# A change to a kernel

A Trainium2 kernel in raw Bass. Each change is traced through the code before it is run; then its result is given, and at the end why.

## The inputs

From the reference program:

~~~python
D_MODEL = 1024
BATCH = 1
SEQ = 1024
DEPTH = 2
GRID_W = 64
CTX_LEN = 256
HEAD_DIM = 64
GROUP_HEADS = 4
GROUP_WIDTH = GROUP_HEADS * HEAD_DIM
N_MIXERS = 4
MIX_WIDTH = N_MIXERS * GROUP_WIDTH
KV_HEADS = 2
KV_GROUPS = GROUP_HEADS // KV_HEADS
KV_WIDTH = KV_HEADS * HEAD_DIM
GDN_CONV = 3
GDN_CHUNK = 64
HGRN_CHUNK = 16
Q_BLOCK = 128
WINDOW = 128
ROPE_THETA = 10000.0
D_FF = 2816
FFN_CONV = 3
N_MOD = 6
EPS = 1e-6
NEG = -1e30
F32 = jnp.float32
IN_SIZES = (
    3 * GROUP_WIDTH,
    GROUP_WIDTH,
    2 * GROUP_HEADS,
    2 * GROUP_HEADS,
    GROUP_WIDTH,
    2 * KV_WIDTH,
    GROUP_WIDTH,
    2 * KV_WIDTH,
    GROUP_WIDTH,
    2 * GROUP_WIDTH,
    GROUP_WIDTH,
    GROUP_WIDTH,
)
IN_WIDTH = sum(IN_SIZES)
kernel_name = 'hybrid_parallel_heads_dit_block'
_drawn_inputs = setup_inputs
def setup_inputs(seed: int = 0) -> dict:
    key = jax.random.key(seed)
    ks = jax.random.split(key, 25)
    def normal(k, shape, scale):
        return jax.random.normal(k, shape, F32) * scale
    def gain(k, shape):
        return 1.0 + 0.05 * jax.random.normal(k, shape, F32)
    dt = jnp.exp(jax.random.uniform(ks[14], (DEPTH, 2, GROUP_HEADS), F32, math.log(1e-3), math.log(1e-1)))
    return {
        'x': normal(ks[0], (BATCH, SEQ, D_MODEL), 1.0),
        'c': normal(ks[1], (BATCH, D_MODEL), 1.0),
        'ctx': normal(ks[2], (BATCH, CTX_LEN, D_MODEL), 1.0),
        'c_ctx': normal(ks[3], (D_MODEL,), 1.0),
        'ada_w': normal(ks[4], (DEPTH, D_MODEL, N_MOD * D_MODEL), D_MODEL ** -0.5),
        'ada_b': normal(ks[5], (DEPTH, N_MOD * D_MODEL), 0.02),
        'norm_pre_mix': gain(ks[6], (DEPTH, D_MODEL)),
        'norm_post_mix': gain(ks[7], (DEPTH, D_MODEL)),
        'norm_pre_ffn': gain(ks[8], (DEPTH, D_MODEL)),
        'norm_post_ffn': gain(ks[9], (DEPTH, D_MODEL)),
        'w_in': normal(ks[10], (DEPTH, D_MODEL, IN_WIDTH), D_MODEL ** -0.5),
        'w_out': normal(ks[11], (DEPTH, MIX_WIDTH, D_MODEL), MIX_WIDTH ** -0.5),
        'gdn_conv_w': normal(ks[12], (DEPTH, GDN_CONV, 3 * GROUP_WIDTH), GDN_CONV ** -0.5),
        'gdn_a_log': jnp.log(jax.random.uniform(ks[13], (DEPTH, 2, GROUP_HEADS), F32, 1.0, 16.0)),
        'gdn_dt_bias': dt + jnp.log(-jnp.expm1(-dt)),
        'gdn_norm': gain(ks[15], (DEPTH, HEAD_DIM)),
        'attn_q_norm': gain(ks[16], (DEPTH, HEAD_DIM)),
        'attn_k_norm': gain(ks[17], (DEPTH, HEAD_DIM)),
        'swa_sink': normal(ks[18], (DEPTH, GROUP_HEADS), 0.5),
        'hgrn_lb_raw': normal(ks[19], (DEPTH, 2, GROUP_WIDTH), 0.5),
        'hgrn_norm': gain(ks[20], (DEPTH, HEAD_DIM)),
        'ffn_w_up': normal(ks[21], (DEPTH, D_MODEL, 2 * D_FF), D_MODEL ** -0.5),
        'ffn_conv_w': normal(ks[22], (DEPTH, FFN_CONV, 2 * D_FF), FFN_CONV ** -0.5),
        'ffn_conv_b': normal(ks[23], (DEPTH, 2 * D_FF), 0.02),
        'ffn_w_down': normal(ks[24], (DEPTH, D_FF, D_MODEL), D_FF ** -0.5),
    }
def setup_inputs(seed=0):
    import zlib
    import numpy as np
    out = dict(_drawn_inputs(seed))
    spreads = {}
    factors = {'gdn_norm': 2.953,
     'attn_q_norm': 8.0,
     'attn_k_norm': 8.0,
     'swa_sink': 59.076,
     'hgrn_lb_raw': 7.213,
     'hgrn_norm': 2.904,
     'ffn_conv_b': 4.096}
    for name, (base, spread) in spreads.items():
        noise = np.random.default_rng([zlib.crc32(name.encode()), seed]).standard_normal(out[name].shape)
        drawn = base * np.exp(spread * noise) if base else spread * noise
        out[name] = jnp.asarray(drawn.astype(out[name].dtype))
    for name, factor in factors.items():
        out[name] = (out[name] * factor).astype(out[name].dtype)
    return out
~~~

## The kernel

This version passes the check below. Parts that the changes do not touch are left out, as marked.

~~~python
from contextlib import ExitStack
import numpy as np
import concourse.bass as bass
from concourse import mybir
ALU = mybir.AluOpType
ACT = mybir.ActivationFunctionType
F32 = mybir.dt.float32
F32R = mybir.dt.float32r
U32 = mybir.dt.uint32
BF16 = mybir.dt.bfloat16
AX_X = mybir.AxisListType.X
P = 128
D_MODEL = 1024
SEQ = 1024
CTX = 256
T = SEQ + CTX
DEPTH = 2
HD = 64
H = 4
KD = D_MODEL // P
# ... lines 21 to 23 left out
FG = 2
# ... lines 25 to 38 left out
V_GCONV = V_POST_FFN + KD
# ... lines 40 to 48 left out
V_SINK = V_LB + DEPTH * 4
# ... lines 50 to 53 left out
N_BLOCKS = ITEM_START[1] + N_IN * ITEM[1]
C_IDENT = 0
C_ONES = C_IDENT + P
# ... lines 57 to 70 left out
SEGS = ((0, 512), (512, 512), (1024, 256))
# ... lines 72 to 104 left out
class Chip:
    def __init__(self, nc):
        self.nc = nc
        self.count = 0
        self.marks = []
        self.lent = {}
    def phase(self):
        self.count += 1
        self.lent = {}
        return ExitStack()
    def sb(self, stack, name, shape, dt=F32, side=None):
        return stack.enter_context(self.nc.sbuf_tensor(f"{name}_{self.count}", shape, dt, side=side))
# ... lines 117 to 120 left out
    def banks(self, stack, name, n):
        return stack.enter_context(self.nc.psum_tensor(f"{name}_{self.count}", [P, n * 512], F32))
    def sem(self, stack, name):
        return stack.enter_context(self.nc.semaphore(f"{name}_{self.count}"))
    def sems(self, stack, name, n):
        return [self.sem(stack, f"{name}{i}") for i in range(n)]
    def mark(self, name):
        if name not in self.lent:
            if len(self.lent) == len(self.marks):
                self.marks.append(Mark(self.sem(self.whole, f"mark{len(self.marks)}")))
            self.lent[name] = self.marks[len(self.lent)]
        return self.lent[name]
    def const(self, col, n=P):
        if col < N_BASE:
            return self.consts[:, col:col + n]
        return self.mix[:, col - N_BASE:col - N_BASE + n]
# ... lines 137 to 144 left out
        self.sem, self.base = sem, 0
    def at(self, n):
        return self.base + n
def load_phase(k, a):
    with k.phase() as st:
        own_a, vecs_dve, diff_act, own_v = (k.sem(st, s) for s in ("own_a", "vecs_dve", "diff_act", "own_v"))
        vecs_in, x_in = k.sem(st, "vecs_in"), k.sem(st, "x_in")
        with k.nc.Block() as block:
            @block.sync
            def _(sp):
                sp.dma_start(k.all_vecs[:, :, :], a["vecs"]).then_inc(vecs_in, 16)
                sp.dma_start(k.consts[:, :], a["consts"][:, 0:N_BASE]).then_inc(x_in, 16)
                sp.dma_start(k.ada_b[:, :], a["ada_b"]).then_inc(x_in, 16)
                sp.dma_start(k.cond[:, :, :], a["cond_cols"]).then_inc(x_in, 16)
                for t in range(2):
                    sp.dma_start(k.xT[:, t, :], a["xT"][:, t, :]).then_inc(k.x_tiles[t].sem, 16)
                sp.wait_ge(x_in, 48)
                sp.sem_inc(x_in, -48)
            @block.scalar
            def _(act):
# ... lines 165 to 167 left out
                for l in range(DEPTH):
                    act.activation(k.all_sink[:, l], k.all_vecs[:, l, V_SINK:V_SINK + H], ACT.Copy,
                                   scale=-float(HD ** 0.5))
# ... lines 171 to 183 left out
            def _(dve):
                dve.memset(k.eps[:, :], EPS)
                dve.memset(k.all_lb[:, 0, 0:4], 0.0)
                dve.memset(k.all_lb[:, 0, 4:8], 1.0).then_inc(own_v, 1)
                dve.wait_ge(own_v, 1)
                dve.sem_inc(own_v, -1)
                dve.wait_ge(vecs_dve, 1)
                dve.sem_inc(vecs_dve, -1)
                dve.tensor_tensor(k.all_lb[:, 1, 0:4], k.all_vecs[:, 1, V_LB + 4:V_LB + 8],
                                  k.all_vecs[:, 1, V_LB:V_LB + 4], ALU.subtract).then_inc(own_v, 1)
                dve.wait_ge(own_v, 1)
                dve.sem_inc(own_v, -1)
                dve.sem_inc(diff_act, 1)
# ... lines 197 to 218 left out
def token_parts(n):
    return [(0, SEQ, 0)] + ([(SEQ, n, 1)] if n > SEQ else [])
def row_factor(k, act, own, out, sums, width):
    act.activation(out, sums, ACT.Ln, scale=1.0 / width, bias=k.eps[:, 0:1]).then_inc(own, 1)
    act.wait_ge(own, 1)
    act.sem_inc(own, -1)
    act.activation(out, out, ACT.Exp, scale=-0.5).then_inc(own, 1)
    act.wait_ge(own, 1)
    act.sem_inc(own, -1)
class Norm:
    def __init__(self, k, st, n, m_shift, m_scale, sq, acc, r, ps, spill=None, ada=None):
        self.k, self.n, self.m_shift, self.m_scale = k, n, m_shift, m_scale
        self.sq, self.acc, self.r, self.ps, self.spill, self.ada = sq, acc, r, ps, spill, ada
        self.sq_full, self.sq_free = k.sems(st, "sq_full", 2), k.sems(st, "sq_free", 2)
        self.acc_pe, self.sum_act, self.root_dve = (k.sem(st, s) for s in ("acc_pe", "sum_act", "root_dve"))
        self.scaled, self.hi_dve, self.hi_pool = (k.sem(st, s) for s in ("scaled", "round_dve", "round_pool"))
        self.even_pe, self.odd_pe, self.spilled = k.sem(st, "even_pe"), k.sem(st, "odd_pe"), k.sem(st, "spilled")
        self.own_a, self.own_v, self.own_p = (k.sem(st, s) for s in ("norm_act", "norm_dve", "norm_pool"))
# ... lines 237 to 239 left out
    def load_ada(self, eng, first):
        for i in range(first, KD, 2):
            eng.dma_start(self.ada_place(i), self.ada[:, i]).then_inc(self.ada_in[i].sem, 16)
# ... lines 243 to 248 left out
    def sync(self, sp):
        if self.ada is not None:
            self.load_ada(sp, 0)
            for t in range(2, KD):
                sp.dma_start(self.k.xT[:, t, :], self.x[:, t, :]).then_inc(self.k.x_tiles[t].sem, 16)
        if self.spill is not None:
            sp.dma_start(self.spill, self.k.xT[:, :, :]).then_inc(self.spilled, 16)
    def scalar(self, act, between):
        k, n, r = self.k, self.n, self.r
# ... lines 258 to 276 stand in the diff
            ins.then_inc(self.rows_done.sem, 1)
        for t in range(KD):
            act.wait_ge(self.scaled, 1)
            act.sem_inc(self.scaled, -1)
# ... lines 281 to 288 left out
    def rest(self, eng, t, own, ready):
# ... lines 290 to 293 left out
        eng.sem_inc(own, -1)
# ... lines 295 to 321 stand in the diff
            dve.tensor_tensor(k.all_mods[:, 0:N_FIRST, :], self.ada_turned[:, 0:2 * N_FIRST].rearrange("p (n s) -> p n s", s=2),
                              widen(k.ada_b[:, 0:N_FIRST], 2), ALU.add).then_inc(own, 1)
# ... lines 324 to 331 stand in the diff
                                               k.mods[:, self.m_scale * KD + t, s:s + 1], r[:, lo:hi],
# ... lines 333 to 337 left out
            ins.then_inc(self.scaled, 1)
# ... lines 339 to 356 left out
        for lo, w in SEGS:
# ... lines 358 to 378 left out
def split_products(pe, ps, w, rhs, n_k, n, ready=None):
    for t in range(n_k):
# ... lines 381 to 383 left out
        for i, (a, b) in enumerate(((0, 0), (1, 0), (0, 1))):
            for lo, width in SEGS:
                if lo < n:
                    mm = pe.matmul(ps[:, lo:lo + width], w[a][:, t, :], rhs[b][:, t, lo:lo + width],
                                   start=(t == 0 and i == 0), stop=(t == n_k - 1 and i == 2))
    return mm
def input_projection_phase(k, a, layer):
# ... lines 391 to 396 stand in the diff
        w_in, w_free, hi_dve, w_pe = (k.sems(st, s, 2) for s in ("w_in", "w_free", "hi_dve", "w_pe"))
        ps_full, ps_free = k.sems(st, "ps_full", 2), k.sems(st, "ps_free", 2)
        out_free = k.sems(st, "out_free", 2)
        own_a, own_v, mix_in = k.sem(st, "own_a"), k.sem(st, "own_v"), k.sem(st, "mix_in")
        pairs = N_IN // 2
        first_tile = N_IN - 1
        n_own = SEQ if layer == DEPTH - 1 else T
        whole_pairs = T_GQ // 2
        item, start = ITEM[layer], ITEM_START[layer]
        ada_w = k.sb(st, "ada_w", [P, 2, item, D_MODEL])
# ... lines 407 to 413 stand in the diff
            extra = k.banks(st, "ada_sums", 2)
            norm.ada_place = lambda i: early[:, i] if i < 5 else late[:, i - 5] if i < 7 else k.mix[:, 0:2 * D_MODEL]
            norm.ada_sums = [ps[0][0:2, 512 * c:512 * c + 512] for c in range(3)] + [extra[0:2, 0:512]]
            norm.x = a["xT"]
            norm.ada_turned = extra[:, 512:1024]
            norm.ada_rows = k.cact[0:2, :, :].rearrange("p s (i c) -> p (s i) c", c=512)
        def load(sp, s, tile):
            sp.wait_ge(w_free[s], 1)
            sp.sem_inc(w_free[s], -1)
            sp.dma_start(raw[:, s], a["w_in"][layer, tile]).then_inc(w_in[s], 16)
        def load_item(act, s, tile):
            act.wait_ge(ada_free[s], 1)
            act.sem_inc(ada_free[s], -1)
            act.dma_start(ada_w[:, s], a[f"ada_rest{layer}"][tile]).then_inc(ada_in[s], 16)
# ... lines 428 to 467 left out
        with k.nc.Block() as block:
            @block.sync
            def _(sp):
# ... lines 471 to 473 left out
                if layer == 0:
                    sp.wait_ge(norm.turned.sem, norm.turned.at(1))
# ... lines 476 to 481 left out
                sp.wait_ge(mix_in, 16)
# ... lines 483 to 489 stand in the diff
                    multiply(pe, 0, T)
                with pe.Fori(0, pairs - whole_pairs) as i:
                    multiply(pe, 1, n_own)
                    multiply(pe, 0, n_own)
            @block.gpsimd
            def _(pool):
                norm.gpsimd(pool, lambda: None)
# ... lines 497 to 518 left out
            def _(act):
# ... lines 520 to 540 left out
                for s in range(2):
# ... lines 542 to 544 left out
                    act.sem_inc(ps_free[s], -1)
# ... lines 546 to 642 stand in the diff
    def __init__(self, tile, dest, taps=None, silu=False, width=None, factor=None, rope=False, to_tokens=None):
        self.tile, self.dest, self.taps, self.silu = tile, dest, taps, silu
        self.width, self.factor, self.rope, self.to_tokens = width, factor, rope, to_tokens
def rows_phase(k, jobs, trig=None):
    with k.phase() as st:
        raw = k.sb(st, "raw", [P, 2, T])
        sq = k.sb(st, "sq", [P, 2, T])
        r = k.sb(st, "r", [P, 2, T])
        rot = k.sb(st, "rot", [P, SEQ]) if trig is not None else None
        ps = [k.banks(st, f"ps{s}", 3) for s in range(2)]
        ps_rot = k.banks(st, "ps_rot", 2)
        raw_in, raw_free = k.sems(st, "raw_in", 2), k.sems(st, "raw_free", 2)
        centre_dve, taps_act, y_dve, sq_pe, sum_act, root_dve = (
            k.sem(st, s) for s in ("centre_dve", "taps_act", "y_dve", "sq_pe", "sum_act", "root_dve"))
        r_free = k.sems(st, "r_free", 2)
        y_pe, rot_dve, pass_pe, tok_dve, tok_free = (
            k.sem(st, s) for s in ("y_pe", "rot_dve", "pass_pe", "tok_dve", "tok_free"))
        own_a, own_v = k.sem(st, "own_a"), k.sem(st, "own_v")
# ... lines 661 to 666 left out
        def scalar_front(act, s, job):
            act.wait_ge(raw_in[s], 16)
            act.sem_inc(raw_in[s], -16)
            if job.taps is not None:
                act.activation(job.dest, raw[:, s, :], ACT.Copy,
                               scale=k.vec(V_GCONV + 6 + job.taps)).then_inc(own_a, 1)
# ... lines 673 to 692 left out
        def scalar_back(act, s, job):
            if job.width is not None:
# ... lines 695 to 698 left out
                act.activation(r[:, s, :], ps[s][:, 0:T], ACT.Sqrt, scale=1.0 / job.width,
                               bias=k.eps[:, 0:1]).then_inc(own_a, 1)
# ... lines 701 to 789 left out
            def _(sp):
                for j, job in enumerate(jobs):
                    if j >= 2:
                        sp.wait_ge(raw_free[j % 2], 1)
                        sp.sem_inc(raw_free[j % 2], -1)
                    sp.dma_start(raw[:, j % 2, :], k.rows[job.tile]).then_inc(raw_in[j % 2], 16)
            @block.scalar
            def _(act):
                in_steps(lambda s, job: scalar_front(act, s, job), lambda s, job: scalar_back(act, s, job))
                for s in range(2):
                    act.wait_ge(raw_free[s], 1)
                    act.sem_inc(raw_free[s], -1)
            @block.vector
            def _(dve):
                for s in range(2):
                    dve.sem_inc(r_free[s], 1)
                in_steps(lambda s, job: vector_front(dve, s, job), lambda s, job: vector_back(dve, s, job))
                for s in range(2):
                    dve.wait_ge(r_free[s], 1)
                    dve.sem_inc(r_free[s], -1)
            @block.tensor
            def _(pe):
                in_steps(lambda s, job: tensor_front(pe, s, job), lambda s, job: tensor_back(pe, s, job))
# ... lines 813 to 815 left out
        sq = k.sb(st, "sq", [P, 2, T])
        r = k.sb(st, "r", [P, 2, T])
        ps = [k.banks(st, f"ps{s}", 3) for s in range(2)]
        z_in = k.sems(st, "z_in", 2)
        o_act, sq_pe, sum_act, root_dve = (k.sem(st, s) for s in ("o_act", "sq_pe", "sum_act", "root_dve"))
        own_a, own_v = k.sem(st, "own_a"), k.sem(st, "own_v")
        with k.nc.Block() as block:
            @block.sync
            def _(sp):
                for s in range(2):
                    sp.dma_start(z[:, s, 0:n], k.rows[z_tile + s][:, 0:n]).then_inc(z_in[s], 16)
# ... lines 827 to 848 left out
            def _(pe):
                for s in range(2):
                    pe.wait_ge(sq_pe, 1)
                    pe.sem_inc(sq_pe, -1)
                    for lo, w in SEGS[0:2 if n == SEQ else 3]:
                        mm = pe.matmul(ps[s][:, lo:lo + w], k.const(C_BLK), sq[:, s, lo:lo + w], start=True, stop=True)
                    mm.then_inc(sum_act, 1)
# ... lines 856 to 878 left out
        came, a_dve, v_act, own_a, own_v = (k.sem(st, s) for s in ("came", "a_dve", "v_act", "own_a", "own_v"))
# ... lines 880 to 882 left out
            def _(sp):
                sp.dma_start(bg[:, :], k.rows[T_BETA][0:HD]).then_inc(came, 16)
# ... lines 885 to 931 left out
        sq = k.sb(st, "sq", [P, 2, T])
        ps = [k.banks(st, f"ps{s}", 3) for s in range(2)]
# ... lines 934 to 942 left out
            def _(sp):
                for j in range(6):
                    if j >= 3:
                        sp.wait_ge(side_done.sem, side_done.at(2 * (j - 2)))
                    sp.dma_start(raw[:, j % 3, :], k.rows[T_GDN[j]]).then_inc(raw_in[j % 3].sem, 16)
# ... lines 948 to 990 left out
            def _(pool):
                for j in range(4):
                    pool.wait_ge(silu_done.sem, silu_done.at(j + 1))
                    if j >= 2:
                        pool.wait_ge(sums_done.sem, sums_done.at(j - 1))
                    pool.tensor_tensor(sq[:, j % 2, :], qkv[:, j, :], qkv[:, j, :], ALU.mult).then_inc(sq_done.sem, 1)
            @block.tensor
            def _(pe):
                for j in range(4):
                    pe.wait_ge(sq_done.sem, sq_done.at(j + 1))
                    if j >= 2:
                        pe.wait_ge(ln_done.sem, ln_done.at(j - 1))
                    for lo, w in SEGS:
                        mm = pe.matmul(ps[j % 2][:, lo:lo + w], k.const(C_BLK), sq[:, j % 2, lo:lo + w],
                                       start=True, stop=True)
                    mm.then_inc(sums_done.sem, 1)
# ... lines 1007 to 1024 left out
        last = [bg_rows[:, 2 * P * d:2 * P * (d + 1)].rearrange("q (r a f) -> q r a f", r=2, a=2) for d in range(2)]
# ... lines 1026 to 1034 left out
        after = k.sb(st, "after", [P, 2, NT, H])
# ... lines 1036 to 1855 left out
            def _(sp):
                order_in = [T_HF + 2 * d + a for a in range(2) for d in range(2)]
                order_in = [order_in[0], order_in[1], T_HQ, order_in[2], order_in[3], T_HQ + 1]
                for a in range(2):
                    for e in range(3):
                        j = 3 * a + e
                        if j >= 2:
                            sp.wait_ge(sig_done.sem, sig_done.at(j - 1))
                        sp.dma_start(raw[:, j % 2, :], k.rows[order_in[j]]).then_inc(raw_in[j % 2].sem, 16)
                        if e == 1:
                            sp.dma_start(v[:, a, :], k.rows[T_HI + a]).then_inc(v_in.sem, 16)
                sp.wait_ge(v_in.sem, v_in.at(32))
# ... lines 1868 to 2188 left out
        for m, count in ((v_in, 32), (sig_done, 6), (rows_done, 4), (clear_done, 1), (masks_done, 1), (zero_done, 1),
                         (diag_in, 4), (started, 2), (queries_scaled, 24), (diag_done, 2 * len(widths)), (diag_read, 2 * len(widths)),
                         (step_done, 24), (lv_done, 24), (dve_merged, 20), (act_merged, 4), (turn_done, 18),
                         (turn_taken, 18), (add_done, 8), (tots_done, 12), (chunk_part, 4), (gathered, 24), (out_done, 4), (out_added, 4)):
# ... lines 2193 to 2203 left out
        ps = [k.banks(st, f"ps{s}", 3) for s in range(2)]
# ... lines 2205 to 2207 left out
        sq = [squares[:, i, :] for i in range(2)]
# ... lines 2209 to 2222 left out
            def _(sp):
                for j in range(4):
                    sp.dma_start(raw[j], k.rows[tiles[j]]).then_inc(raw_in[j].sem, 16)
                for g in range(2):
                    sp.wait_ge(hi_done.sem, hi_done.at(1 + g))
                    sp.dma_start(KB[own_rows[g], g, :].bitcast(F32), KA[own_rows[g], g, :].bitcast(F32)).then_inc(dup_in.sem, 16)
                for x in range(2):
                    for g in range(2):
                        sp.wait_ge(hi_done.sem, hi_done.at(3 + 2 * x + g))
                        sp.dma_start(QA[far_rows[g], 2 * g + x, :].bitcast(F32),
                                     QA[own_rows[g], 2 * g + x, :].bitcast(F32)).then_inc(dup_in.sem, 16)
                sp.wait_ge(dup_in.sem, dup_in.at(6 * 16))
# ... lines 2235 to 2410 left out
        count = len(blocks)
        first_unit = [sum(len(b.units) for b in blocks[:n]) for n in range(count + 1)]
        scale = HD ** -0.5
# ... lines 2414 to 2624 left out
            def _(sp):
                sp.dma_start(table[:, :], a["consts"][:, N_MIX:NC]).then_inc(came, 16)
                sp.wait_ge(came, 16)
                sp.sem_inc(came, -16)
# ... lines 2629 to 2638 left out
class Refresh:
    def __init__(self, k, segs, orders, m_gate, m_shift, m_scale, y, sq1, sq2, acc1, acc2, r1, r2, sums):
        self.k, self.segs, self.orders = k, segs, orders
        self.m_gate, self.m_shift, self.m_scale = m_gate, m_shift, m_scale
# ... lines 2643 to 2648 left out
    def mark(self, name):
        return self.k.mark(name)
# ... lines 2651 to 2654 left out
        lo, w = self.segs[s]
# ... lines 2656 to 2687 left out
        sum1_done, ln1_done, scaled = (self.mark(m) for m in "sum1_done ln1_done scaled".split())
# ... lines 2689 to 2698 left out
    def scale_y(self, dve, s, p):
        w, t = self.segs[s][1], self.orders[s][p]
        r1_done, scaled = self.mark("r1_done"), self.mark("scaled")
# ... lines 2702 to 2705 left out
    def add_x(self, dve, s, p):
        t = self.orders[s][p]
        scaled, x_added = self.mark("scaled"), self.mark("x_added")
# ... lines 2709 to 2743 left out
        at = 256 * (s % 2)
# ... lines 2745 to 2756 left out
        act.activation(self.factor2_of(s), self.factor2_of(s), ACT.Exp, scale=-0.5).then_inc(r2_done.sem, 1)
# ... lines 2758 to 2772 left out
    def upper(self, act, s, t):
        h_done, hi_done = self.mark("h_done"), self.mark("hi_done")
        act.wait_ge(h_done.sem, h_done.at(8 * s + t + 1))
        act.activation(self.k.hi[:, t, self.cols(s)], self.k.h[:, t, self.cols(s)], ACT.Identity,
                       bias=self.mod(self.m_shift, s, t)).then_inc(hi_done.sem, 1)
# ... lines 2778 to 2789 left out
def segment_products(pe, place, w, rhs, cols, n_k, wait=None):
    for t in range(n_k):
        if wait is not None:
# ... lines 2793 to 2797 left out
def mix_out_ffn_phase(k, a, layer, n):
    with k.phase() as st:
        f = k.xT
        segs = [(0, 512)] + [(lo, 256) for lo in range(512, n, 256)]
        last = len(segs) - 1
        tiles = range(KD)
# ... lines 2804 to 2809 stand in the diff
        at_g -= 4 * 2 * FG * T
        g_whole, g_lo = k.twin(st, "g_whole", [P, 2, FG, T])
        y = k.sb(st, "y", [P, 2, T])
        at_y = k.nc.sbuf_base - 4 * 2 * T
        ps = [k.banks(st, f"ps{s}", 3) for s in range(2)]
        spare = k.banks(st, "spare", 2)
# ... lines 2816 to 2821 stand in the diff
        sq1, sq2 = over("sq1", [P, 2, 512], at_g + 32768), over("sq2", [P, 2, 512], at_g + 36864)
        acc1, acc2 = over("acc1", [P, 2, 512], at_y), over("acc2", [P, 512], at_y + 4096)
        r1, r2 = over("r1", [P, 512], at_y + 6144), over("r2", [P, 512], at_y + 8192)
# ... lines 2825 to 2845 left out
        wu_in, wu_free, wu_pool, wu_pe = (k.sems(st, s, 2) for s in ("wu_in", "wu_free", "wu_pool", "wu_pe"))
        wd_in, wd_free, wd_pool, wd_pe = (k.sems(st, s, 2) for s in ("wd_in", "wd_free", "wd_pool", "wd_pe"))
        up_act, down_dve, ps_free, centre_dve, y_free = (
            k.sems(st, s, 2) for s in ("up_act", "down_dve", "ps_free", "centre_dve", "y_free"))
        taps_act, gate_pool, value_pool, whole_act, hi_pool, g_pe = (
# ... lines 2851 to 2856 stand in the diff
        def place_of(i):
# ... lines 2858 to 2865 left out
        def load_up(sp, j, u, s):
            sp.wait_ge(wu_free[s], 1)
            sp.sem_inc(wu_free[s], -1)
            sp.dma_start(wu_raw[:, s], a["w_up"][layer, s * KF + j * FG + u]).then_inc(wu_in[s], 16)
        def load_down(sp, j):
            for u in range(FG):
# ... lines 2872 to 2877 stand in the diff
                sp.sem_inc(wu_free[u], -1)
                sp.dma_start(last_raw[:, u], a["w_down"][layer, (N_FG - 1) * FG + u]).then_inc(wd_in[u], 16)
        def sync_group(sp, j, first=False, last=False):
# ... lines 2881 to 2944 left out
        def round_down(act, hi=wd_hi, raw=wd_raw):
# ... lines 2946 to 2952 left out
        def centre(act, j, u, s):
# ... lines 2954 to 2962 left out
            act.activation(y[:, s, 0:n], ps[s][:, 0:n], ACT.Identity, scale=k.taps[:, s, 1:2],
                           bias=k.taps[:, s, 3:4]).then_inc(own["act"], 1)
# ... lines 2965 to 3008 left out
        def vector_down(dve, first=False, last_group=False):
            def add(o, src, lo, hi):
# ... lines 3011 to 3014 left out
# ... lines 3015 to 3020 stand in the diff
                    dve.wait_ge(spare_dve, 1)
                    dve.sem_inc(spare_dve, -1)
                    add(o, spare[:, :], 0, SEQ)
                    dve.sem_inc(spare_free, 1)
# ... lines 3025 to 3030 stand in the diff
                if o == KD - 1 and not last_group:
                    for u in range(FG):
# ... lines 3033 to 3038 stand in the diff
# ... lines 3039 to 3043 left out
        def rest_down(pool, hi=wd_hi, raw=wd_raw, lo=wd_lo):
# ... lines 3045 to 3077 left out
        with k.nc.Block() as block:
            @block.sync
            def _(sp):
# ... lines 3081 to 3083 left out
                for j, (t, before) in enumerate(loads):
# ... lines 3085 to 3088 left out
                    sp.dma_start(w_raw[t % 4], a["w_out"][layer, t]).then_inc(w_in[t % 4].sem, 16)
                    if j == 5:
                        sp.dma_start(wu_raw[:, 0], a["w_up"][layer, 0]).then_inc(wu_in[0], 16)
                sp.wait_ge(out_done.sem, out_done.at(end - 3))
                sp.dma_start(wu_raw[:, 1], a["w_up"][layer, KF]).then_inc(wu_in[1], 16)
# ... lines 3094 to 3099 left out
                        sync_group(sp, i * 2 + (1 + b))
# ... lines 3101 to 3106 stand in the diff
                    pe.wait_ge(w_lo_done.sem, w_lo_done.at(load_of[i] + 1))
# ... lines 3108 to 3120 left out
                with pe.Fori(0, N_FG // 2) as i:
                    for b in range(2):
# ... lines 3123 to 3128 stand in the diff
                    act.activation(k.hi[:, t, cols(s)], k.oT[:, t, cols(s)], ACT.Copy).then_inc(o_hi_done.sem, 1)
# ... lines 3130 to 3163 left out
                        scalar_group(act, i * 2 + (1 + b), 1 - b)
# ... lines 3165 to 3170 stand in the diff
                    dve.wait_ge(o_hi_done.sem, o_hi_done.at(8 * s + t + 1))
# ... lines 3172 to 3237 left out
                with dve.Fori(0, N_FG // 2 - 1) as i:
                    for b in range(2):
# ... lines 3240 to 3245 stand in the diff
                    dve.wait_ge(ps_free[s], 1)
# ... lines 3247 to 3282 left out
                    pool.sem_inc(y_free[s], -1)
# ... lines 3284 to 3301 stand in the diff
        k.whole = st
        k.rows = nc.dram_tensor("rows", (N_IN, P, T), F32).ap()
        k.x_dram = nc.dram_tensor("x_spilled", (P, KD, T), F32).ap()
# ... lines 3305 to 3307 left out
        k.all_mods = k.sb(st, "mods", [P, N_BLOCKS, 2])
        k.eps = k.sb(st, "eps", [P, 1])
# ... lines 3310 to 3316 left out
        k.xT = k.sb(st, "xT", [P, KD, T])
        load_phase(k, a)
        for layer in range(DEPTH):
# ... lines 3320 to 3323 left out
            with ExitStack() as trunk:
# ... lines 3325 to 3334 left out
                with ExitStack() as inner:
# ... lines 3336 to 3346 stand in the diff
    def cols(v):
        return np.asarray(v).reshape(-1, P).T
    def tiles(w, n_k):
# ... lines 3350 to 3352 left out
    ada = np.asarray(ada_w).transpose(0, 2, 1).reshape(-1, P, D_MODEL)
    ada = np.concatenate([ada, np.zeros((N_BLOCKS - len(ada), P, D_MODEL), ada.dtype)])
# ... lines 3355 to 3362 left out
    w_in, vecs, ins = np.asarray(w_in), [], []
# ... lines 3364 to 3366 left out
        for at in (0, 512):
            q = rest[:, at:at + 256].reshape(-1, H, HD)[:, heads]
            rest[:, at:at + 256] = q.reshape(-1, 256)
        last = np.zeros((D_MODEL, P), w.dtype)
# ... lines 3371 to 3406 left out
~~~

## The check

Each version is built for the chip and then run in the instruction-level simulator with its race detector on. The run must end, and the outputs must be finite and agree with the reference within bounds. A version can fail by a data race, a semaphore race, a deadlock, NaN or inf, wrong values, a read of memory that it has not written, or a refusal by the build. The simulator fills memory that was never written with NaN and refuses most reads of bytes that still belong to an earlier tile.

## Change 1, to the kernel above

~~~diff
--- before.py
+++ after.py
@@ -258,19 +258,20 @@
         if self.ada is not None:
             self.load_ada(act, 1)
             act.activation(k.cond[:, :, :], k.cond[:, :, :], ACT.Silu).then_inc(self.cond_done.sem, 1)
-        for t in range(KD):
-            if self.ada is not None:
+        if self.ada is None:
+            between()
+        else:
+            for t in range(KD):
                 act.wait_ge(k.x_tiles[t].sem, k.x_tiles[t].at(16))
-            if t >= 2:
-                act.wait_ge(self.sq_free[t % 2], 1)
-                act.sem_inc(self.sq_free[t % 2], -1)
-            act.activation(self.sq[:, t % 2, 0:n], k.xT[:, t, 0:n], ACT.Square).then_inc(self.sq_full[t % 2], 1)
-        between()
-        act.wait_ge(self.sum_act, 1)
-        act.sem_inc(self.sum_act, -1)
-        row_factor(k, act, self.own_a, r[:, 0:n], self.ps[:, 0:n], D_MODEL)
-        act.sem_inc(self.root_dve, 1)
-        if self.ada is not None:
+                if t >= 2:
+                    act.wait_ge(self.sq_free[t % 2], 1)
+                    act.sem_inc(self.sq_free[t % 2], -1)
+                act.activation(self.sq[:, t % 2, 0:n], k.xT[:, t, 0:n], ACT.Square).then_inc(self.sq_full[t % 2], 1)
+            between()
+            act.wait_ge(self.sum_act, 1)
+            act.sem_inc(self.sum_act, -1)
+            row_factor(k, act, self.own_a, r[:, 0:n], self.ps[:, 0:n], D_MODEL)
+            act.sem_inc(self.root_dve, 1)
             act.wait_ge(self.ada_done.sem, self.ada_done.at(1))
             for i, place in enumerate(self.ada_sums):
                 ins = act.activation(self.ada_rows[:, i, :], place, ACT.Copy)
@@ -295,27 +296,28 @@
         eng.sem_inc(ready, 1)
     def vector(self, dve, between):
         k, n, acc, r, own = self.k, self.n, self.acc, self.r, self.own_v
-        for t in range(KD):
-            dve.wait_ge(self.sq_full[t % 2], 1)
-            dve.sem_inc(self.sq_full[t % 2], -1)
-            if t == 0:
-                ins = dve.tensor_copy(acc[:, 0:n], self.sq[:, 0, 0:n])
-            else:
-                ins = dve.tensor_tensor(acc[:, 0:n], acc[:, 0:n], self.sq[:, t % 2, 0:n], ALU.add)
-            if t < KD - 2:
-                ins.then_inc(own, 1)
-                dve.wait_ge(own, 1)
-                dve.sem_inc(own, -1)
-                dve.sem_inc(self.sq_free[t % 2], 1)
-            elif t < KD - 1:
-                ins.then_inc(own, 1)
-                dve.wait_ge(own, 1)
-                dve.sem_inc(own, -1)
-            else:
-                ins.then_inc(own, 1)
-                dve.wait_ge(own, 1)
-                dve.sem_inc(own, -1)
-                dve.sem_inc(self.acc_pe, 1)
+        if self.ada is not None:
+            for t in range(KD):
+                dve.wait_ge(self.sq_full[t % 2], 1)
+                dve.sem_inc(self.sq_full[t % 2], -1)
+                if t == 0:
+                    ins = dve.tensor_copy(acc[:, 0:n], self.sq[:, 0, 0:n])
+                else:
+                    ins = dve.tensor_tensor(acc[:, 0:n], acc[:, 0:n], self.sq[:, t % 2, 0:n], ALU.add)
+                if t < KD - 2:
+                    ins.then_inc(own, 1)
+                    dve.wait_ge(own, 1)
+                    dve.sem_inc(own, -1)
+                    dve.sem_inc(self.sq_free[t % 2], 1)
+                elif t < KD - 1:
+                    ins.then_inc(own, 1)
+                    dve.wait_ge(own, 1)
+                    dve.sem_inc(own, -1)
+                else:
+                    ins.then_inc(own, 1)
+                    dve.wait_ge(own, 1)
+                    dve.sem_inc(own, -1)
+                    dve.sem_inc(self.acc_pe, 1)
         between()
         if self.ada is not None:
             dve.wait_ge(self.turned.sem, self.turned.at(1))
@@ -324,8 +326,8 @@
             dve.wait_ge(own, 1)
             dve.sem_inc(own, -1)
             combine_gain(dve, k, 0, 1, own)
-        dve.wait_ge(self.root_dve, 1)
-        dve.sem_inc(self.root_dve, -1)
+            dve.wait_ge(self.root_dve, 1)
+            dve.sem_inc(self.root_dve, -1)
         for t in range(KD):
             for lo, hi, s in token_parts(n):
                 ins = dve.scalar_tensor_tensor(k.h[:, t, lo:hi], k.xT[:, t, lo:hi],
@@ -391,6 +393,7 @@
     with k.phase() as st:
         w_hi = k.sb(st, "w_hi", [P, 2, KD, P], F32R)
         raw, w_lo = k.twin(st, "w_raw", [P, 2, KD, P])
+        assert layer == 0 or k.nc.sbuf_base == k.factor_at
         out = k.sb(st, "rows", [P, 2, T])
         sq, acc = k.sb(st, "sq", [P, 2, T]), k.sb(st, "acc", [P, T])
         ps = [k.banks(st, f"ps{s}", 3) for s in range(2)]
@@ -407,7 +410,7 @@
         k.cact, k.scratch = k.sb(st, "cact", [P, 2, D_MODEL]), k.sb(st, "scratch", [P, D_MODEL])
         ada_in, ada_free = k.sems(st, "item_in", 2), k.sems(st, "item_free", 2)
         cond_in, cond_dve = k.sem(st, "cond_in"), k.sem(st, "cond_dve")
-        norm = Norm(k, st, T, 0, 1, sq, acc, out[:, 0, :], ps[1], ada=a["ada_first"] if layer == 0 else None)
+        norm = Norm(k, st, T, 0, 1, sq, acc, k.factor if layer else out[:, 0, :], ps[1], ada=a["ada_first"] if layer == 0 else None)
         if layer == 0:
             early = k.h[:, :, :].rearrange("p t n -> p (t n)").rearrange("p (i c) -> p i c", c=2 * D_MODEL)
             late = ada_w[:, :, :, :].rearrange("p s n c -> p s (n c)")
@@ -483,7 +486,8 @@
                 sp.sem_inc(mix_in, -16)
             @block.tensor
             def _(pe):
-                norm.tensor(pe)
+                if layer == 0:
+                    norm.tensor(pe)
                 multiply(pe, 0, T, (norm.even_pe, norm.odd_pe))
                 with pe.Fori(0, whole_pairs) as i:
                     multiply(pe, 1, T)
@@ -546,97 +550,6 @@
                     act.wait_ge(out_free[s], 16)
                     act.sem_inc(out_free[s], -16)
         norm.close()
-def residual_phase(k, y, x, n, m_gate, reload=None):
-    with k.phase() as st:
-        sq = k.sb(st, "sq", [P, 2, T])
-        acc = k.sb(st, "acc", [P, T])
-        r = k.sb(st, "r", [P, T])
-        ps = k.banks(st, "ps", 3)
-        sq_full, sq_free = k.sems(st, "sq_full", 2), k.sems(st, "sq_free", 2)
-        acc_pe, sum_act, root_dve = (k.sem(st, s) for s in ("acc_pe", "sum_act", "root_dve"))
-        own_a, own_v, x_in, scaled = (k.sem(st, s) for s in ("own_a", "own_v", "x_in", "scaled"))
-        own_p, x_dve = k.sem(st, "own_p"), k.sem(st, "x_dve")
-        with k.nc.Block() as block:
-            @block.scalar
-            def _(act):
-                for t in range(KD):
-                    if t >= 2:
-                        act.wait_ge(sq_free[t % 2], 1)
-                        act.sem_inc(sq_free[t % 2], -1)
-                    act.activation(sq[:, t % 2, 0:n], y[:, t, 0:n], ACT.Square).then_inc(sq_full[t % 2], 1)
-                act.wait_ge(sum_act, 1)
-                act.sem_inc(sum_act, -1)
-                row_factor(k, act, own_a, r[:, 0:n], ps[:, 0:n], D_MODEL)
-                act.sem_inc(root_dve, 1)
-            @block.vector
-            def _(dve):
-                for t in range(KD):
-                    dve.wait_ge(sq_full[t % 2], 1)
-                    dve.sem_inc(sq_full[t % 2], -1)
-                    if t == 0:
-                        ins = dve.tensor_copy(acc[:, 0:n], sq[:, 0, 0:n])
-                    else:
-                        ins = dve.tensor_tensor(acc[:, 0:n], acc[:, 0:n], sq[:, t % 2, 0:n], ALU.add)
-                    if t < KD - 2:
-                        ins.then_inc(own_v, 1)
-                        dve.wait_ge(own_v, 1)
-                        dve.sem_inc(own_v, -1)
-                        dve.sem_inc(sq_free[t % 2], 1)
-                    elif t < KD - 1:
-                        ins.then_inc(own_v, 1)
-                        dve.wait_ge(own_v, 1)
-                        dve.sem_inc(own_v, -1)
-                    else:
-                        ins.then_inc(own_v, 1)
-                        dve.wait_ge(own_v, 1)
-                        dve.sem_inc(own_v, -1)
-                        dve.sem_inc(acc_pe, 1)
-                dve.wait_ge(root_dve, 1)
-                dve.sem_inc(root_dve, -1)
-                for t in range(KD):
-                    for lo, hi, s in token_parts(n):
-                        ins = dve.scalar_tensor_tensor(y[:, t, lo:hi], y[:, t, lo:hi],
-                                                       k.mods[:, m_gate * KD + t, s:s + 1], r[:, lo:hi],
-                                                       ALU.mult, ALU.mult)
-                        if hi < n or t % 2:
-                            ins.then_inc(own_v, 1)
-                            dve.wait_ge(own_v, 1)
-                            dve.sem_inc(own_v, -1)
-                    if t % 2 == 0:
-                        ins.then_inc(scaled, 1)
-                if reload is not None:
-                    dve.wait_ge(x_dve, 16)
-                    dve.sem_inc(x_dve, -16)
-                for t in range(1, KD, 2):
-                    last = dve.tensor_tensor(k.xT[:, t, 0:n], x[:, t, 0:n], y[:, t, 0:n], ALU.add)
-                last.then_inc(own_v, 1)
-                dve.wait_ge(own_v, 1)
-                dve.sem_inc(own_v, -1)
-            @block.gpsimd
-            def _(pool):
-                if reload is not None:
-                    pool.wait_ge(x_in, 16)
-                    pool.sem_inc(x_in, -16)
-                for t in range(0, KD, 2):
-                    pool.wait_ge(scaled, 1)
-                    pool.sem_inc(scaled, -1)
-                    last = pool.tensor_tensor(k.xT[:, t, 0:n], x[:, t, 0:n], y[:, t, 0:n], ALU.add)
-                last.then_inc(own_p, 1)
-                pool.wait_ge(own_p, 1)
-                pool.sem_inc(own_p, -1)
-            @block.tensor
-            def _(pe):
-                pe.wait_ge(acc_pe, 1)
-                pe.sem_inc(acc_pe, -1)
-                for lo, w in SEGS:
-                    if lo < n:
-                        mm = pe.matmul(ps[:, lo:lo + w], k.const(C_ONES), acc[:, lo:lo + w], start=True, stop=True)
-                mm.then_inc(sum_act, 1)
-            if reload is not None:
-                @block.sync
-                def _(sp):
-                    sp.dma_start(x[:, 0:KD:2, :], reload[:, 0:KD:2, :]).then_inc(x_in, 16)
-                    sp.dma_start(x[:, 1:KD:2, :], reload[:, 1:KD:2, :]).then_inc(x_dve, 16)
 def conv_parts(n):
     return [(0, SEQ)] + ([(SEQ, n)] if n > SEQ else [])
 class Job:
@@ -2804,6 +2717,7 @@
         orders = [list(tiles) if s % 2 == 0 else list(reversed(tiles)) for s in range(last + 1)]
         wu_hi = k.sb(st, "wu_hi", [P, 2, KD, P], F32R)
         wu_raw, wu_lo = k.twin(st, "wu_raw", [P, 2, KD, P])
+        k.factor_at = k.nc.sbuf_base
         wd_hi = k.sb(st, "wd_hi", [P, FG, D_MODEL], F32R)
         wd_raw, wd_lo = k.twin(st, "wd_raw", [P, FG, D_MODEL])
         g_hi, at_g = k.sb(st, "g_hi", [P, 2, FG, T], F32R), k.nc.sbuf_base
@@ -2816,6 +2730,7 @@
         sums = [spare[:, 0:512], spare[:, 512:1024]]
         def over(name, shape, offset, dt=F32):
             return k.nc.alloc_sbuf_tensor_at(f"{name}_{k.count}", shape, dt, offset=offset)
+        factor = k.factor = over("factor", [P, T], k.factor_at)
         mixed = [over("mixed_even", [P, KD, 512], at_g), over("mixed_odd", [P, KD, 256], at_g + 16384)]
         w_more, more_raw = over("w_more", [P, KD, P], at_g + 24576, F32R), over("more_raw", [P, KD, P], at_g + 28672)
         more_lo = over("more_lo", [P, KD, P], at_g + 28672, F32R)
@@ -2851,6 +2766,10 @@
             k.sem(st, s) for s in ("taps_act", "gate_pool", "value_pool", "whole_act", "hi_pool", "g_pe"))
         own = {e: k.sem(st, f"own_{e}") for e in ("act", "dve", "pool")}
         spare_dve, spare_free = k.sem(st, "spare_dve"), k.sem(st, "spare_free")
+        x_back, x_closed, stored, f_done, fsq_done, facc_done, fsum_done, fln_done, froot_done, fscaled = (
+            k.mark(m) for m in "x_back x_closed stored f_done fsq_done facc_done fsum_done fln_done froot_done fscaled".split())
+        xsq_done, xpart_done, xln_done, xroot_done = (k.mark(m) for m in "xsq_done xpart_done xln_done xroot_done".split())
+        facc, froot = g_whole[:, 1, 0, 0:n], g_whole[:, 1, 1, 0:n]
         parts = conv_parts(n)
         whole = "p s t m -> p s (t m)"
         last_raw, last_hi, last_lo = (x[:, :, :, :].rearrange(whole) for x in (wu_raw, wu_hi, wu_lo))
@@ -2872,6 +2791,14 @@
                 sp.wait_ge(wd_free[u], 1)
                 sp.sem_inc(wd_free[u], -1)
                 sp.dma_start(wd_raw[:, u], a["w_down"][layer, j * FG + u]).then_inc(wd_in[u], 16)
+        def close_layer(sp):
+            for t in tiles:
+                sp.dma_start(k.h[:, t, 0:n], k.x_dram[:, t, 0:n]).then_inc(x_back.sem, 16)
+            if layer == DEPTH - 1:
+                for t in tiles:
+                    sp.wait_ge(x_closed.sem, x_closed.at(t + 1))
+                    sp.dma_start(a["out"][:, t, :], k.xT[:, t, 0:SEQ]).then_inc(stored.sem, 16)
+                sp.wait_ge(stored.sem, stored.at(16 * KD))
         def load_last_down(sp):
             for u in range(FG):
                 sp.wait_ge(wu_free[u], 1)
@@ -3015,6 +2942,8 @@
                 ins.then_inc(own["dve"], 1)
                 dve.wait_ge(own["dve"], 1)
                 dve.sem_inc(own["dve"], -1)
+                if last_group and hi == n:
+                    dve.sem_inc(f_done.sem, 1)
             for o in range(KD):
                 s = o % 2
                 if o == 1:
@@ -3025,6 +2954,8 @@
                     if n > SEQ:
                         add(o, ps[1][:, SEQ:n], SEQ, n)
                         dve.sem_inc(ps_free[1], 1)
+                    if last_group:
+                        add_square(dve, 0)
                     continue
                 dve.wait_ge(down_dve[s], 1)
                 dve.sem_inc(down_dve[s], -1)
@@ -3033,6 +2964,31 @@
                         dve.sem_inc(wd_free[u], 1)
                 add(o, ps[s][:, 0:n], 0, n)
                 dve.sem_inc(ps_free[s], 1)
+                if last_group:
+                    add_square(dve, o - 1)
+            if last_group:
+                add_square(dve, KD - 1)
+        def add_square(dve, o):
+            if o < 1:
+                return
+            dve.wait_ge(fsq_done.sem, fsq_done.at(o + 1))
+            if o > 1:
+                dve.wait_ge(facc_done.sem, facc_done.at(o - 1))
+            dve.tensor_tensor(facc, facc, y[:, o % 2, 0:n], ALU.add).then_inc(facc_done.sem, 1)
+        def close_rows(dve):
+            dve.wait_ge(froot_done.sem, froot_done.at(1))
+            dve.wait_ge(x_back.sem, x_back.at(16 * KD))
+            for t in tiles:
+                for lo, hi, c in token_parts(n):
+                    ins = dve.scalar_tensor_tensor(f[:, t, lo:hi], f[:, t, lo:hi], k.mods[:, 5 * KD + t, c:c + 1],
+                                                   froot[:, lo:hi], ALU.mult, ALU.mult)
+                ins.then_inc(fscaled.sem, 1)
+                if t:
+                    close_tile(dve, t - 1)
+            close_tile(dve, KD - 1)
+        def close_tile(dve, t):
+            dve.wait_ge(fscaled.sem, fscaled.at(t + 1))
+            dve.tensor_tensor(f[:, t, 0:n], k.h[:, t, 0:n], f[:, t, 0:n], ALU.add).then_inc(x_closed.sem, 1)
         def rest_up(pool, s):
             pool.wait_ge(wu_pool[s], 1)
             pool.sem_inc(wu_pool[s], -1)
@@ -3101,6 +3057,7 @@
                 sync_group(sp, N_FG - 2)
                 sync_group(sp, N_FG - 1, last=True)
                 load_last_down(sp)
+                close_layer(sp)
             @block.tensor
             def _(pe):
                 for i, (s, p, t) in enumerate(instances):
@@ -3123,6 +3080,19 @@
                         tensor_up(pe)
                         tensor_down(pe, b)
                 tensor_down(pe, 0, (last_hi, last_lo))
+                pe.wait_ge(facc_done.sem, facc_done.at(KD - 1))
+                for lo, w in SEGS:
+                    if lo < n:
+                        mm = pe.matmul(ps[0][:, lo:lo + w], k.const(C_ONES), facc[:, lo:lo + w], start=True, stop=True)
+                mm.then_inc(fsum_done.sem, 1)
+                if layer < DEPTH - 1:
+                    pe.wait_ge(f_done.sem, f_done.at(KD))
+                    for t in tiles:
+                        pe.wait_ge(xsq_done.sem, xsq_done.at(t + 1))
+                        for lo, w in SEGS:
+                            mm = pe.matmul(ps[1][:, lo:lo + w], k.const(C_ONES), y[:, t % 2, lo:lo + w],
+                                           start=(t == 0), stop=(t == KD - 1))
+                        mm.then_inc(xpart_done.sem, 1)
             @block.scalar
             def _(act):
                 def round_o(s, t):
@@ -3165,6 +3135,27 @@
                 scalar_group(act, N_FG - 2, 1)
                 scalar_group(act, N_FG - 1, 0, last=True)
                 round_down(act, last_hi, last_raw)
+                for o in tiles:
+                    act.wait_ge(f_done.sem, f_done.at(o + 1))
+                    if o > 2:
+                        act.wait_ge(facc_done.sem, facc_done.at(o - 2))
+                    act.activation(y[:, o % 2, 0:n] if o else facc, f[:, o, 0:n], ACT.Square).then_inc(fsq_done.sem, 1)
+                act.wait_ge(fsum_done.sem, fsum_done.at(1))
+                act.activation(froot, ps[0][:, 0:n], ACT.Ln, scale=1.0 / D_MODEL, bias=k.eps[:, 0:1]).then_inc(fln_done.sem, 1)
+                act.wait_ge(fln_done.sem, fln_done.at(1))
+                act.activation(froot, froot, ACT.Exp, scale=-0.5).then_inc(froot_done.sem, 1)
+                if layer < DEPTH - 1:
+                    for t in tiles:
+                        act.wait_ge(x_closed.sem, x_closed.at(t + 1))
+                        if t > 1:
+                            act.wait_ge(xpart_done.sem, xpart_done.at(t - 1))
+                        act.activation(y[:, t % 2, 0:n], f[:, t, 0:n], ACT.Square).then_inc(xsq_done.sem, 1)
+                    act.wait_ge(xpart_done.sem, xpart_done.at(KD))
+                    act.activation(factor[:, 0:n], ps[1][:, 0:n], ACT.Ln, scale=1.0 / D_MODEL, bias=k.eps[:, 0:1])\
+                        .then_inc(xln_done.sem, 1)
+                    act.wait_ge(xln_done.sem, xln_done.at(1))
+                    act.activation(factor[:, 0:n], factor[:, 0:n], ACT.Exp, scale=-0.5).then_inc(xroot_done.sem, 1)
+                    act.wait_ge(xroot_done.sem, xroot_done.at(1))
             @block.vector
             def _(dve):
                 def rest_o(s, t):
@@ -3240,6 +3231,7 @@
                         vector_up(dve)
                         vector_down(dve)
                 vector_down(dve, last_group=True)
+                close_rows(dve)
                 dve.wait_ge(spare_free, 1)
                 dve.sem_inc(spare_free, -1)
                 for s in range(2):
@@ -3284,18 +3276,17 @@
         ref.close()
         for q in range(4):
             w_in[q].base += 16 * len([t for t, _ in loads if t % 4 == q])
+        for m in (x_back, stored):
+            m.base += 16 * KD if m is x_back or layer == DEPTH - 1 else 0
+        for m, count in ((x_closed, KD), (f_done, KD), (fsq_done, KD), (facc_done, KD - 1), (fsum_done, 1), (fln_done, 1),
+                         (froot_done, 1), (fscaled, KD)):
+            m.base += count
+        if layer < DEPTH - 1:
+            for m, count in ((xsq_done, KD), (xpart_done, KD), (xln_done, 1), (xroot_done, 1)):
+                m.base += count
         for m, count in ((w_hi_done, len(loads)), (w_lo_done, len(loads)), (o_hi_done, end), (o_lo_done, end),
                          (out_done, end), (evicted, end), (spilled, 16 * (last + 1))):
             m.base += count
-def store_phase(k, a):
-    with k.phase() as st:
-        done = k.sem(st, "done")
-        with k.nc.Block() as block:
-            @block.sync
-            def _(sp):
-                sp.dma_start(a["out"], k.xT[:, :, 0:SEQ]).then_inc(done, 16)
-                sp.wait_ge(done, 16)
-                sp.sem_inc(done, -16)
 def build(nc, a):
     k = Chip(nc)
     with ExitStack() as st:
@@ -3336,11 +3327,6 @@
                     k.count += 1
                     k.hi = k.sb(inner, "h_hi", [P, KD, T], F32R)
                     mix_out_ffn_phase(k, a, layer, n)
-            with ExitStack() as inner:
-                k.count += 1
-                x = k.sb(inner, "x_old", [P, KD, T])
-                residual_phase(k, k.xT, x, n, 5, reload=k.x_dram)
-        store_phase(k, a)
 def layouts(x, c, ctx, c_ctx, ada_w, ada_b, norm_pre_mix, norm_post_mix, norm_pre_ffn, norm_post_ffn,
             w_in, w_out, gdn_conv_w, gdn_a_log, gdn_dt_bias, gdn_norm, attn_q_norm, attn_k_norm,
             swa_sink, hgrn_lb_raw, hgrn_norm, ffn_w_up, ffn_conv_w, ffn_conv_b, ffn_w_down):
~~~

### Trace

1. The hunks in diff order.
- `Norm.scalar`: squares, row factor and `root_dve` run only with `ada`; otherwise just `between()`.
- `Norm.vector`: square sums and the `root_dve` wait run only with `ada`.
- `input_projection_phase`: an assert that `sbuf_base == k.factor_at`; `r` becomes `k.factor` in layer 1; `norm.tensor(pe)` only in layer 0.
- `residual_phase` and `store_phase`, with their calls, are removed.
- `mix_out_ffn_phase`: `k.factor_at` and the overlay `factor`; 14 marks; `facc` and `froot` in `g_whole[:, 1]`; `close_layer` on SP; `f_done` and `add_square` in `vector_down`; `close_rows`; new tails on PE, ACT and DVE; mark bases.

2. Norm in layer 1, semaphore balance. ACT drops the `sq_full` increments, the `sq_free` waits, the `sum_act` wait and the `root_dve` increment. DVE drops the matching `sq_full` waits, `sq_free` and `acc_pe` increments and the `root_dve` wait. PE drops `norm.tensor`, which consumed `acc_pe` and produced `sum_act`. Nothing waits on a missing increment. The ada part stays inside the `else`, since `act.wait_ge(self.ada_done...` is at the same indent as the row factor. Both engines still run `between()` once, and `scaled` is still produced for each t. Layer 0 keeps its old order.

3. Does `k.factor` survive until layer 1 reads it? It is `[P, T]` at the base reached after `wu_hi` and `wu_raw`: 5120 bytes within `wd_hi`'s 2·1024·4 = 8192. In layer 1, `w_hi` and `raw` have the same shapes as `wu_hi` and `wu_raw`, and the assert puts `rows` (`out`) exactly at that address. Thus factor coincides with `out[:, 0, :]`, which was the old `r`. Writes to `out[:, 0]` keep whatever ordering protected the old `r`. `w_hi` and `raw`, which may be filled early, lie below it. `sq`, `acc` and `ada_w` lie above `out`. Whether the assert holds depends on the allocations in left-out lines 3320 to 3334. Equal tile sizes make it plausible; no printed line contradicts it.

4. Is `wd_hi` finished when ACT writes `factor`? N_FG is 2816/128/2 = 11. PE's loop runs five trips of two, with downs for groups 0 to 9; group 10 uses `tensor_down(pe, 0, (last_hi, last_lo))`, whose weights lie in the wu slots. The last reads of `wd_hi` are group 9's matmuls, before group 10's on PE. The Trainium skill says matmuls complete in program order. ACT writes `factor` after `xpart_done` reaches 8, which comes from later matmuls. Closed.

5. `facc` and `froot` are in slot 1 of `g_whole`, sharing bytes with `g_lo`. Slot 1 was last read by group 9's down; group 10 uses slot 0. ACT's first write to `facc` waits for `f_done.at(1)`: DVE has consumed o = 0 of group 10, whose matmuls follow all of group 9's. Closed by `act.wait_ge(f_done.sem, f_done.at(o + 1))`.

6. `y` as square buffer. Group 10's `y` feeds g, and g feeds the o = 0 down sums, so `f_done` 1 also covers the earlier use of `y`. Trips on ACT: o = 0 writes `facc`; o = 1 writes y[1]; o = 2 writes y[0]; o = 3 writes y[1] after `facc_done` 1, which is `add_square(1)`, y[1]'s reader; o = 4 waits for 2; o = 7 waits for 5, the reader of y[1] at o = 5. On DVE, `add_square(1)` waits for `fsq_done` 2, covering `facc` and y[1]; `add_square(2)` waits for `fsq_done` 3 and `facc_done` 1; `add_square(7)` waits for 8 and 6. The total is 7 increments, matching `KD - 1`.

7. Can that exchange deadlock? DVE calls `add_square(o - 1)` after `add(o)` and after `dve.sem_inc(ps_free[s], 1)`, so PE is free to go on. ACT's square o - 1 needs `f_done` o, already given. For o = 5 in DVE: `add_square(4)` needs square 4, which needs `facc_done` 2, given two calls earlier. ACT finishes `round_down(act, last_hi, last_raw)` first, so PE's weights do not depend on the tail. No cycle.

8. `f_done` counts. For o = 1 with n = 1280, `add(o, spare, 0, SEQ)` has hi = 1024 and gives none; the SEQ to n part gives one. With n = 1024 the spare add gives the one. All others give one at hi = n: 8 in each layer. The increment follows a wait on `own["dve"]`, so f is written.

9. PSUM reuse. The `facc` sums go to `ps[0]` after `facc_done` 7, behind DVE's read of `ps[0]` for o = 6. The x sums go to `ps[1]` after `f_done` 8, behind the o = 7 read. ACT reads `ps[0]` while PE may later write `ps[1]`: different banks. In `ps[1]` each of the three segments has its own bank, `start` at t = 0 only, and accumulates to t = 7; no second group opens there. Operands are fp32 in SBUF.

10. Overwriting f. `close_rows` waits for `froot_done`, and DVE already awaited all eight squares, so ACT's reads of f are over. With n = 1280, tile t has two scaling instructions and only the second increments `fscaled`. Is the first covered? VectorE's queue is strict FIFO as the Trainium skill's PSUM page states, and a held instruction can only start later; the wait sits on the later one before `close_tile` reads. The old code waited between the halves, but those write disjoint columns and do not read each other. `load_phase` signals three memsets by the last in the same way. It closes on that order, with a little doubt left.

11. `k.h` as landing place. SP's loads follow `load_last_down`, which waits for `wu_free[0]` and `wu_free[1]`. Those are the frees after the last u of group 10's up, and `wu_lo` shares `wu_raw`'s bytes, so a slot can only be freed after its lo products. All up matmuls reading h are then done. The line freeing the slots is left out. `k.h` takes fp32 DMA data in layer 0 already, so no cast arises. `x_dram` holds the spill; f could not be overwritten by the first down without the spill having landed, and that chain runs through DVE, PE and ACT to SP. The wait itself is left out.

12. `x_back`: 8 loads of 16 each, and DVE waits for the full 128, so partial counts cannot pass. `stored`: 128, only in the last layer, where SP waits for each `x_closed` and for the total. Bases: `x_back` 128; `stored` 128 only in the last layer; the x marks only in layer 0; the rest as counted. All agree.

13. Factor of the new x. ACT squares tile t after `x_closed` t + 1 into y[t % 2]; t = 2 waits for `xpart_done` 1. The first writes to y[0] and y[1] follow `fsum_done`, thus all seven adds. Ln, wait, Exp, wait on `xroot_done`. The arithmetic equals the old norm's: mean of squares over 1024, eps, power -0.5. The gate index 5 and operand order equal the removed phase's.

14. Space: `x_old` goes and only overlays come. The fourteen are marks, which `k.mark` lends from the pool `k.marks`, beside some tens of semaphores in this phase.

15. Weighing: no fault was found in the printed lines. The riskiest access is layer 1's read of `k.factor` across phases, closed by `assert layer == 0 or k.nc.sbuf_base == k.factor_at` and by its coincidence with the old `r`. What could still fail is that assert, or an unseen free of h. A pass is forecast.

Verdict before the run: it passes the check (chance of passing: 85 in 100).

### Result

The version passed the check.

## Why change 1 passed

A near version read memory that it had not written, or went out of bounds:

~~~text
RuntimeError: Attempt to read data for sbuf tensor rows_21 (id: 182) accessed memory that's potentially conflicting with
  - factor_19_12607 (line 2732, 
~~~

From that version to this one:

~~~diff
--- before.py
+++ after.py
@@ -411,5 +411,5 @@
         ada_in, ada_free = k.sems(st, "item_in", 2), k.sems(st, "item_free", 2)
         cond_in, cond_dve = k.sem(st, "cond_in"), k.sem(st, "cond_dve")
-        norm = Norm(k, st, T, 0, 1, sq, acc, out[:, 0, :], ps[1], ada=a["ada_first"] if layer == 0 else None)
+        norm = Norm(k, st, T, 0, 1, sq, acc, k.factor if layer else out[:, 0, :], ps[1], ada=a["ada_first"] if layer == 0 else None)
         if layer == 0:
             early = k.h[:, :, :].rearrange("p t n -> p (t n)").rearrange("p (i c) -> p i c", c=2 * D_MODEL)
@@ -2731,5 +2731,5 @@
         def over(name, shape, offset, dt=F32):
             return k.nc.alloc_sbuf_tensor_at(f"{name}_{k.count}", shape, dt, offset=offset)
-        factor = over("factor", [P, T], k.factor_at)
+        factor = k.factor = over("factor", [P, T], k.factor_at)
         mixed = [over("mixed_even", [P, KD, 512], at_g), over("mixed_odd", [P, KD, 256], at_g + 16384)]
         w_more, more_raw = over("w_more", [P, KD, P], at_g + 24576, F32R), over("more_raw", [P, KD, P], at_g + 28672)
~~~

The change is most exposed where layer 1 uses a row factor that layer 0's last phase computed. ACT writes it through the overlay `over("factor", [P, T], k.factor_at)`, and layer 1's DVE reads it as `r[:, lo:hi]` after the phase has closed and its space has been given out again.

Two things keep this right. `assert layer == 0 or k.nc.sbuf_base == k.factor_at` fixes the address: the new `rows` tensor starts there, so `rows[:, 0]` covers the factor's 5120 bytes. And `k.factor if layer else out[:, 0, :]` reads the bytes under the tensor that wrote them.

The near version had the same address but passed `out[:, 0, :]` in both layers. Its message names the pair: a read for `rows_21` hit memory "potentially conflicting with" `factor_19_12607`. The deciding rule comes from that message and the stated check: most reads, under another name, of bytes that still belong to an earlier tensor are refused. The two lines that differ keep the handle as `k.factor` and hand it to `Norm`.

On a chip the near version would address the same bytes, so its failure looks like the checker's alone; not run.

The trace in hindsight. Step 3 decided it, but it closed on the address: "factor coincides with `out[:, 0, :]`". The near version had that coincidence and was refused; the handle `k.factor` in `Norm` was the missing half, though step 15 does name the read of `k.factor`.

Step 1's "14 marks" is right: the two printed lists hold ten and four. Steps 6, 8 and 12 recount correctly: 7 adds, 8 `f_done`, 128 for `x_back`.

Step 3's assert rested on left-out allocations, and step 11's frees and spill wait on left-out lines. The pass settles the assert, and in the simulator the reload into `k.h` and step 10's single `fscaled` increment.

To carry over. When a value is carried across phases at a fixed address, check both that the later allocation leaves its bytes alone until the read and that the read uses the tensor handle that wrote them.
